# A change to a kernel

A Trainium2 kernel in raw Bass. Each change is traced through the code before it is run; then its result is given, and at the end why.

## The inputs

From the reference program:

~~~python
D_MODEL = 1024
BATCH = 1
SEQ = 1024
DEPTH = 1
CHUNK = 64
Q_BLOCK = 128
FOX_HEAD_DIM = 64
FOX_WIDTH = D_MODEL // 2
FOX_HEADS = FOX_WIDTH // FOX_HEAD_DIM
MLSTM_HEAD_DIM = 128
MLSTM_WIDTH = D_MODEL - FOX_WIDTH
MLSTM_HEADS = MLSTM_WIDTH // MLSTM_HEAD_DIM
MIX_WIDTH = FOX_WIDTH + MLSTM_WIDTH
CONV_WIDTH = 4
D_FF = 2816
N_MOD = 9
EPS = 1e-6
IN_SIZES = (FOX_WIDTH, FOX_WIDTH, FOX_WIDTH, FOX_HEADS,
            MLSTM_WIDTH, MLSTM_WIDTH, MLSTM_WIDTH, MLSTM_WIDTH, MLSTM_HEADS, MLSTM_HEADS)
IN_COLS = sum(IN_SIZES)
kernel_name = 'hymba_fox_mlstm_macaron_adaln'
_drawn_inputs = setup_inputs
def setup_inputs(seed: int = 0) -> dict:
    key = jax.random.key(seed)
    ks = jax.random.split(key, 20)
    f32 = jnp.float32
    def dense(k, shape, fan_in):
        return jax.random.normal(k, shape, f32) * fan_in ** -0.5
    def small(k, shape, s=0.02):
        return jax.random.normal(k, shape, f32) * s
    L = DEPTH
    return {
        'x': jax.random.normal(ks[0], (BATCH, SEQ, D_MODEL), f32),
        'c': jax.random.normal(ks[1], (BATCH, D_MODEL), f32),
        'w_ada': dense(ks[2], (L, D_MODEL, N_MOD * D_MODEL), D_MODEL),
        'b_ada': small(ks[3], (L, N_MOD * D_MODEL)),
        'w_ffn1_in': dense(ks[4], (L, D_MODEL, 2 * D_FF), D_MODEL),
        'w_ffn1_out': dense(ks[5], (L, D_FF, D_MODEL), D_FF),
        'w_mix_in': dense(ks[6], (L, D_MODEL, IN_COLS), D_MODEL),
        'b_fox_f': jnp.linspace(1.0, 5.0, FOX_HEADS, dtype=f32)[None] + small(ks[7], (L, FOX_HEADS), 0.1),
        'b_m_i': small(ks[8], (L, MLSTM_HEADS), 0.1),
        'b_m_f': jnp.linspace(3.0, 6.0, MLSTM_HEADS, dtype=f32)[None] + small(ks[9], (L, MLSTM_HEADS), 0.1),
        'w_conv': dense(ks[10], (L, CONV_WIDTH, 2 * MLSTM_WIDTH), CONV_WIDTH),
        'b_conv': small(ks[11], (L, 2 * MLSTM_WIDTH)),
        'g_mhn': 1.0 + small(ks[12], (L, MLSTM_WIDTH)),
        'w_mix_out': dense(ks[13], (L, MIX_WIDTH, D_MODEL), MIX_WIDTH),
        'w_ffn2_in': dense(ks[14], (L, D_MODEL, 2 * D_FF), D_MODEL),
        'w_ffn2_out': dense(ks[15], (L, D_FF, D_MODEL), D_FF),
        'g_final': 1.0 + small(ks[16], (D_MODEL,)),
    }
def setup_inputs(seed=0):
    import zlib
    import numpy as np
    out = dict(_drawn_inputs(seed))
    spreads = {}
    factors = {'b_m_i': 64.0, 'b_conv': 8.0, 'g_mhn': 24.86, 'g_final': 2.836}
    for name, (base, spread) in spreads.items():
        noise = np.random.default_rng([zlib.crc32(name.encode()), seed]).standard_normal(out[name].shape)
        drawn = base * np.exp(spread * noise) if base else spread * noise
        out[name] = jnp.asarray(drawn.astype(out[name].dtype))
    for name, factor in factors.items():
        out[name] = (out[name] * factor).astype(out[name].dtype)
    return out
~~~

## The kernel

This version passes the check below. Parts that the changes do not touch are left out, as marked.

~~~python
import math
from collections import namedtuple
from contextlib import ExitStack
import concourse.bass as bass
from concourse import mybir
F32 = mybir.dt.float32
F32R = mybir.dt.float32r
BF16 = mybir.dt.bfloat16
ALU = mybir.AluOpType
ACT = mybir.ActivationFunctionType
AX = mybir.AxisListType
P = 128
BANK = 512
EPS = 1e-6
NEG = -1e30
Part = namedtuple("Part", "sync gpsimd scalar vector tensor")
class Core:
    X, H_HI, H_LO = 0, 32, 64
# ... lines 19 to 22 left out
    G, U, ADA, SMALL, S_TEMP = 172, 180, 188, 199, 203.125
# ... lines 24 to 30 left out
        self.S, self.D = x.shape[1], x.shape[2]
        self.KD = self.D // P
        self.NS = self.S // P
        self.NH = self.S // BANK
        self.ident = self.sb("ident", [P, P])
# ... lines 36 to 41 left out
        self.bank = ctx.enter_context(nc.psum_tensor("bank", [P, 8, BANK], F32))
        self.mod_rows = nc.dram_tensor("mod_rows", (9 * self.D,), F32, kind="Internal").ap()
    def sb(self, name, shape, dt=F32, ctx=None):
        return (ctx or self.ctx).enter_context(self.nc.sbuf_tensor(name, shape, dt))
    def at(self, name, shape, kb, dt=F32):
        return self.nc.alloc_sbuf_tensor_at(name, shape, dt, offset=self.origin + int(kb * 1024))
# ... lines 48 to 59 left out
class Norm:
    def __init__(self, core, tag, shift, scale1, junk, xn, first_bank, places=None, dve_tiles=(5, 7),
                 all_dve=False, columns=None):
# ... lines 63 to 104 left out
    def scale(self, dve, t):
# ... lines 106 to 132 left out
        for half in range(2):
# ... lines 134 to 141 left out
    def keep_hi(self, act, t):
        for half in range(2):
# ... lines 144 to 149 left out
            for k in range(4):
                ins = act.activation(self._h(self.c.h_hi, t, half)[:, k, :], self._turned(t, half)[:, k, :], ACT.Identity,
                                     bias=self.columns[:, 4 * half + k:4 * half + k + 1])
            ins.then_inc(self.hi_done, 1)
    def keep_lo(self, dve, t):
        for half in range(2):
# ... lines 156 to 162 left out
            for k in range(4):
                ins = dve.scalar_tensor_tensor(h_lo[:, k, :], turned[:, k, :], self.columns[:, 4 * half + k:4 * half + k + 1],
                                               h_hi[:, k, :].bitcast(F32), ALU.add, ALU.subtract)
            ins.then_inc(self.lo_done, 1)
    def halve_act(self, act, t, hv):
        for half in range(2):
            turned, to = self._turned(t, half), hv.tile(t, half)
            act.wait_ge(self.turned, 2 * t + half + 1)
            if t < 4 or half:
                ins = act.copy(self._h(self.c.h_hi, t, half), turned)
            if t < 4 or not half:
                if t < 4:
                    ins.then_inc(self.hi_done, 1)
                ins = act.copy(to, turned)
            ins.then_inc(self.hi_done, 1)
    def halve_dve(self, dve, t, hv, stored):
        for half in range(2):
# ... lines 180 to 184 left out
            if t >= 4:
                cols = slice((t - 4) * P, (t - 3) * P)
# ... lines 187 to 200 left out
        for half in range(2):
# ... lines 202 to 209 left out
class HalvedInput:
# ... lines 211 to 214 left out
        at = lambda n, *a: core.at(f"{tag}_{n}", *a)
# ... lines 216 to 258 left out
    def cut_hi(self, act, op, ready=None):
        for k in range(4):
# ... lines 261 to 264 left out
            act.copy(self.hi(op, k), self.source(op, k)).then_inc(self.hi_done[op], 1)
    def cut_lo(self, eng, op, after=None, ks=range(4)):
# ... lines 267 to 302 left out
class InWeights:
# ... lines 304 to 308 left out
    def __init__(self, core, tag, buf, w_in, first, plain=False):
        self.c, self.buf, self.first, self.plain = core, buf, first, plain
# ... lines 311 to 388 left out
    def cut_hi(self, act, b, m, freed=None):
# ... lines 390 to 399 left out
        act.copy(self.hi(q), self.source(b, m)).then_inc(self.hi_done, 1)
# ... lines 401 to 407 left out
        c, KD, D = core, core.KD, core.D
# ... lines 409 to 422 left out
        at = [c.SMALL]
# ... lines 424 to 453 left out
class Start:
# ... lines 455 to 457 left out
    COLS, G = 896, 32
# ... lines 459 to 491 left out
    def wait_summed(self, eng, half, k, part=1):
# ... lines 493 to 502 left out
        KD, D = self.c.KD, self.c.D
# ... lines 504 to 550 left out
    def pool_part(self, pool):
        c = self.c
        pool.memset(c.ident[:, :], 0.0).then_inc(self.consts, 1)
        pool.wait_ge(self.consts, 1)
        pool.affine_select(out=c.ident[:, :], in_=c.ident[:, :], compare_op=ALU.not_equal,
                           fill=1.0, base=0, pattern=[[-1, P]], channel_multiplier=1).then_inc(self.consts, 1)
# ... lines 557 to 559 left out
        for t in range(c.NS):
            pool.wait_ge(self.squared, t + 1)
            pool.tensor_scalar(c.rms[:, 1, t:t + 1], c.rms[:, 0, t:t + 1], 1.0 / c.D, EPS,
                               ALU.mult, ALU.add).then_inc(self.rms_done, 1)
# ... lines 564 to 567 left out
    def pool_fold(self, pool):
        G, ident = self.G, self.c.ident
        quarter = lambda j: ident[:, j * G:(j + 1) * G]
        pool.tensor_tensor(self.fold[:, :], quarter(0), quarter(1), ALU.add).then_inc(self.consts, 1)
        for j in range(2, P // G):
            pool.wait_ge(self.consts, 3 + j)
            pool.tensor_tensor(self.fold[:, :], self.fold[:, :], quarter(j), ALU.add).then_inc(self.consts, 1)
# ... lines 575 to 582 left out
    def scale(self, act, t):
# ... lines 584 to 586 left out
        act.activation(self.xn[t % 2], self.c.xres[:, t, :], ACT.Copy,
                       scale=self.c.rms[:, 2, t:t + 1]).then_inc(self.xn_done, 1)
    def keep_high(self, act, t):
        act.wait_ge(self.turned, 2 * t + 2)
        act.copy(self.hv.tile(t, 1), self._turned_src(t, 1)).then_inc(self.kept_high, 1)
# ... lines 592 to 599 left out
        c, KD = self.c, self.c.KD
# ... lines 601 to 618 left out
        for half in range(2):
# ... lines 620 to 623 left out
    def pe_lead(self, pe):
        c, KD = self.c, self.c.KD
        pe.wait_ge(self.consts, 4)
        pe.wait_ge(self.small_loaded, 32)
        pe.transpose(c.bank[:, 0, 0:3 * KD], self.brow[:, :], c.ident[0:3 * KD, 0:3 * KD]).then_inc(self.b_turned, 1)
# ... lines 629 to 634 left out
    def pe_columns(self, pe, half, columns, vector, first, ks=range(4)):
        KD = self.c.KD
# ... lines 637 to 644 left out
        first = k == self.BY_PE[half][0]
# ... lines 646 to 653 left out
    def dve_sum(self, dve, half, k):
# ... lines 655 to 659 left out
        elif half == 0 and k == self.BY_DVE[0][-1]:
            self.wait_summed(dve, half, self.BY_DVE[half][n - 1])
            for part in range(2):
                cut = lambda t: t.rearrange("p (v n) -> p v n", v=2)[:, :, part * 2 * P:(part + 1) * 2 * P]
                dve.scalar_tensor_tensor(cut(acc), cut(piece), c_k, cut(acc), ALU.mult, ALU.add).then_inc(self.summed, 1)
        else:
            self.wait_summed(dve, half, self.BY_DVE[half][n - 1])
            dve.scalar_tensor_tensor(acc, piece, c_k, acc, ALU.mult, ALU.add).then_inc(self.summed, 1)
    def dve_lead(self, dve):
        c, KD = self.c, self.c.KD
# ... lines 670 to 677 left out
    def dve_cols(self, dve, half, part):
        KD = self.c.KD
        dve.wait_ge(self.cols_ready, 2 * half + part + 1)
        for v in range(2):
            r = v * KD + half * KD // 2 + 2 * part
            at = slice(r, r + 2)
            dve.scalar_tensor_tensor(self.mcol[:, at], self.c.bank[:, self.COLS_BANK[half][part], at], float(v),
                                     self.bcol[:, at], ALU.add, ALU.add).then_inc(self.cols_kept, 1)
        dve.wait_ge(self.cols_kept, 4 * half + 2 * part + 2)
    def dve_modulate(self, dve, k):
        if k == 0:
            dve.wait_ge(self.kept_high, 4)
        KD, piece, made = self.c.KD, self.hv.source(("b11", "b21")[k // 4], k % 4), (self.h_b11, self.h_b21)[k // 4]
        dve.tensor_scalar(piece, piece, self.mcol[:, KD + k:KD + k + 1], self.mcol[:, k:k + 1],
                          ALU.mult, ALU.add).then_inc(made, 1)
    def act_modulate(self, act, op, k):
        tiles, half = (4, 0) if op == "b11" else (self.c.NS, ("b12", "b22").index(op))
        KD, r, piece = self.c.KD, 4 * half + k, self.hv.source(op, k)
# ... lines 696 to 698 left out
        act.activation(piece, piece, ACT.Identity, scale=self.mcol[:, KD + r:KD + r + 1],
                       bias=self.mcol[:, r:r + 1]).then_inc({"b11": self.h_b11, "b12": self.h_b12, "b22": self.h_b22}[op], 1)
    def dve_rest(self, dve, b, k):
        c, last = self.c.KD * (b - 1) + k, self.c.KD - 1
# ... lines 703 to 708 left out
        else:
            dve.wait_ge(self.rest_summed, self.sums_by(c))
            dve.scalar_tensor_tensor(acc, self.rest_piece[c % 2], c_k, acc, ALU.mult, ALU.add).then_inc(self.rest_summed, 1)
# ... lines 712 to 738 left out
class PlainStep:
# ... lines 740 to 744 left out
    def cut_hi(self, act, op, k, ready):
        act.wait_ge(ready, k + 1)
        act.copy(self.hv.hi(op, k), self.hv.source(op, k)).then_inc(self.hv.hi_done[op], 1)
# ... lines 748 to 793 left out
        for bank, i in ((4, U2), (6, U3)):
# ... lines 795 to 842 left out
    def tensor(self, pe, p_ready):
        c, hv, w, st = self.c, self.hv, self.weights, self.start
        for half in range(2):
            for k in range(8):
# ... lines 847 to 859 left out
                for i in range(4):
# ... lines 861 to 865 left out
                    cols = slice(k % 4 * P, (k % 4 + 1) * P)
# ... lines 867 to 883 left out
class FfnOut:
    ORDER = ("p1", "p5", "p6", "p3", "p7", "p2", "p4")
    X = ("p1", "p6", "p7", "p4")
# ... lines 887 to 946 left out
        before = self.ORDER[self.ORDER.index(p) - 1] if p != "p7" else "p6"
# ... lines 948 to 952 left out
    def cut_hi(self, act, n):
# ... lines 954 to 957 left out
        act.copy(self.op(self.buf.a_hi, n), self.a_source(n)).then_inc(self.hi_done, 1)
# ... lines 959 to 962 left out
        act.copy(self.op(self.buf.w_hi, n), self.w_source(n)).then_inc(self.hi_done, 1)
# ... lines 964 to 970 left out
        last = range(len(self.items) - self.BY_TILE, len(self.items))
# ... lines 972 to 986 left out
    def multiply_tile(self, pe, n, i):
        p, j = self.items[n]
        at = self.ORDER.index(p)
        bank = (4 if p in self.X else 0) + i
# ... lines 991 to 993 left out
        cols = slice(i * P, (i + 1) * P)
        a_hi, a_lo = self.op(self.buf.a_hi, n)[:, cols], self.op(self.buf.a_lo, n)[:, cols]
        w_hi, w_lo = self.op(self.buf.w_hi, n), self.op(self.buf.w_lo, n)
        dst, first = self.c.bank[:, bank, :], j == 0 and p in self.FRESH
# ... lines 998 to 1001 left out
        at, d = self.ORDER.index(p), self.TARGET[p][1]
# ... lines 1003 to 1010 left out
    def add(self, dve, p, i):
        at, (h, d) = self.ORDER.index(p), self.TARGET[p]
# ... lines 1013 to 1016 left out
        dve.tensor_tensor(part, self.buf.tmp[:, e % 2, :], part, ALU.add).then_inc(self.added, 1)
# ... lines 1018 to 1030 left out
def ffn(core, tag, buf, halved, weights, w_out, spill, x_dram, gate_row, next_mod=None, g_final=None, out=None,
        start_in=None, after=None, lead=None):
    nc, KD, D, NS = core.nc, core.KD, core.D, core.NS
# ... lines 1034 to 1059 left out
        after.first_sems, after.last_sems = core.sems[:used_first], core.sems[used_first:]
# ... lines 1061 to 1073 left out
    def sync(sp):
# ... lines 1075 to 1144 left out
        else:
# ... lines 1146 to 1148 left out
            for t in range(4, NS):
                for half, done, n in ((1, half_scaled, t - 3), (0, norm.scaled, t + 1)):
                    cols = slice(half * BANK, (half + 1) * BANK)
                    sp.wait_ge(done, n)
                    sp.dma_start(out[0, t * P:(t + 1) * P, cols], core.xres[:, t, cols]).then_inc(stored, 16)
# ... lines 1154 to 1194 left out
    def scalar(act):
        def keep_s1(b, g):
# ... lines 1197 to 1202 left out
            act.copy(dst, core.bank[:, g, :]).then_inc(s1_kept, 1)
        def keep_sum(b, p, g, dst, kept, *free):
# ... lines 1205 to 1207 left out
            act.copy(dst, core.bank[:, BANK_OF[p] + g, :]).then_inc(kept, 1)
# ... lines 1209 to 1299 left out
    def vector(dve):
# ... lines 1301 to 1306 left out
        def sum_onto(b, p, g, src, dst, made):
            dve.wait_ge(p_ready, weights.after(b, p, g))
            dve.tensor_tensor(dst, core.bank[:, bank_of(b, p) + g, :], src, ALU.add).then_inc(made, 1)
# ... lines 1310 to 1555 left out
class Chain:
    def __init__(self, eng, sem):
        self.eng, self.sem, self.base, self.done, self.per = eng, sem, 0, 0, 0
    def at(self, i):
        if isinstance(i, int) and i == 0:
            self.start, self.per = self.done, 0
        elif self.per == 0:
            self.per = self.done - self.start
        if not (isinstance(i, int) and i == 0):
            self.base, self.done = i * self.per, self.start
    def leave(self, n):
        self.base, self.done = 0, self.start + n * self.per
    def __call__(self, ins):
        ins.then_inc(self.sem, 1)
        self.done += 1
        self.eng.wait_ge(self.sem, self.base + self.done)
class MixerStart:
    EARLY = 4
    GATES_BANK = (7, 2)
    def __init__(self, core, w_mix_in, b_fox_f, b_m_i, b_m_f, w_conv, b_conv, g_mhn):
        KD = core.KD
        FH, MH, TAPS = b_fox_f.shape[1], b_m_i.shape[1], w_conv.shape[1]
        NG = FH + 2 * MH
        self.core, self.biases, self.w_conv, self.b_conv, self.g_mhn = (core, (b_fox_f, b_m_i, b_m_f), w_conv,
                                                                        b_conv, g_mhn)
        self.w_in = w_mix_in.rearrange("a (k p) n -> (a p) k n", p=P)
        self.NG, self.FH, self.MH, self.TAPS, self.FW = NG, FH, MH, TAPS, core.D // 2
        sb = lambda n, *a: core.sb(f"mx_{n}", *a, ctx=self.ctx)
# ... lines 1584 to 1605 left out
    def w_cut_hi(self, act, slot, c, freed=None, is_gated=None, dst=None):
# ... lines 1607 to 1613 left out
        act.copy(dst, self.raw_w[:, slot, :]).then_inc(self.w_hi_done[slot], 1)
    def load(self, sp):
        FH, MH, NG, TAPS, FW, w_in = self.FH, self.MH, self.NG, self.TAPS, self.FW, self.w_in
# ... lines 1617 to 1620 left out
        with self.core.nc.allow_non_contiguous_dma(reason="16 gate columns"):
            sp.dma_start(self.gw_raw[:, :, 0:FH], w_in[:, :, COL_F:COL_F + FH]).then_inc(self.small_loaded, 16)
            sp.dma_start(self.gw_raw[:, :, FH:NG], w_in[:, :, COL_MG:COL_MG + 2 * MH]).then_inc(self.small_loaded, 16)
# ... lines 1624 to 1633 left out
    def cut_hi(self, act):
# ... lines 1635 to 1637 left out
        act.copy(self.gw[:, :, 0, :], self.gw_raw[:, :, :]).then_inc(self.gw_hi_done, 1)
# ... lines 1639 to 1672 left out
    def first_values(self, pe, t):
        c, tok = self.core, slice(t * P, (t + 1) * P)
        for k in range(self.EARLY):
            slot, cols = k // 2, slice(k % 2 * BANK, (k % 2 + 1) * BANK)
# ... lines 1677 to 1682 left out
def mixer(core, ms, w_mix_in, b_fox_f, b_m_i, b_m_f, w_conv, b_conv, g_mhn, w_mix_out,
          gate_row, x_spill):
    nc, KD, D, S, NS = core.nc, core.KD, core.D, core.S, core.NS
    FH, MH = b_fox_f.shape[1], b_m_i.shape[1]
    FW = D // 2
    HD = FW // FH
    MW = D - FW
    PAIRS = FH // 2
    TAPS = w_conv.shape[1]
    COL_Q, COL_K, COL_V, COL_F = 0, FW, 2 * FW, 3 * FW
    COL_MQ = COL_F + FH
    COL_MK, COL_MV, COL_MO, COL_MG = COL_MQ + MW, COL_MQ + 2 * MW, COL_MQ + 3 * MW, COL_MQ + 4 * MW
    NG = FH + 2 * MH
    NR = FH + MH
# ... lines 1697 to 1700 left out
    gate_rows = nc.dram_tensor("gate_rows", (NR * S,), F32, kind="Internal").ap()
# ... lines 1702 to 1706 left out
    sb = lambda n, *a: core.sb(f"mx_{n}", *a, ctx=ms.ctx)
    NCONST = (TAPS + 1) * 2 * MH + MH
    consts = sb("consts", [P, NCONST])
    mask_m = sb("mask_m", [P, P])
# ... lines 1711 to 1716 stand in the diff
    zrow_kept = s("zrow_kept")
    z_ready, z_done = s("z_ready"), s("z_done")
# ... lines 1719 to 1721 left out
    rows_turned, rows_kept, rows_stored = s("rows_turned"), s("rows_kept"), s("rows_stored")
# ... lines 1723 to 1729 left out
    pv_ready, y_done = s("pv_ready"), s("y_done")
# ... lines 1731 to 1733 left out
    max_done, args_done, weights_done = s("max_done"), s("args_done"), s("weights_done")
    conv_done, silu_done = s("conv_done"), s("silu_done")
    sig_done, sg_done = s("sig_done"), s("sg_done")
# ... lines 1737 to 1743 stand in the diff
    gate_loaded, gated = s("gate_loaded"), s("gated")
    x_spilled, wo_loaded, wo_gated = s("x_spilled"), s("wo_loaded"), s("wo_gated")
# ... lines 1746 to 1751 left out
    fsb = lambda n, *a: core.sb(f"mx_{n}", *a, ctx=fox)
# ... lines 1753 to 1759 left out
    esb = lambda n, *a: core.sb(f"mx_{n}", *a, ctx=early)
# ... lines 1761 to 1765 left out
    before = esb("before", [P, NS, FH])
    rows_in = esb("rows_in", [P, NR, NS])
    rows_out = esb("rows_out", [NR * NS, P])
# ... lines 1769 to 1779 left out
    yT_ml = core.sb("mx_yT_ml", [P, MH, S], ctx=late)
    mo = core.sb("mx_mo", [P, S], ctx=late)
    ml = ExitStack()
    msb = lambda n, *a: core.sb(f"mx_{n}", *a, ctx=ml)
# ... lines 1784 to 1787 left out
    mqT = msb("mqT", [P, S])
    mkT = msb("mkT", [P, NS * V1])
    kw = msb("kw", [P, NS * V1])
    dec = msb("dec", [P, S])
    arg = msb("arg", [P, 4, NS])
    mst = msb("mst", [P, NS + 1])
    tiny = msb("tiny", [P, 8, NS])
    sq_junk = msb("sq_junk", [P, P])
# ... lines 1796 to 1802 stand in the diff
    states = mkT[:, :].rearrange("p (c v) -> p c v", v=V1)
    o_all = kw[:, :].rearrange("p (c v) -> p c v", v=V1)
# ... lines 1805 to 1807 left out
    C_MV = (2 + PAIRS, 2 + PAIRS)
    C_M = (4 + PAIRS, 4 + PAIRS)
# ... lines 1810 to 1815 stand in the diff
        pool.tensor_tensor(lo, raw_w[:, slot, :], hi.bitcast(F32), ALU.subtract).then_inc(w_lo_done[slot], 1)
    def cut_y_lo(eng, k, done):
# ... lines 1818 to 1825 left out
    def token_product(pe, k, t, bank=None):
        slot, cols = k // 2 % 2, slice(k % 2 * BANK, (k % 2 + 1) * BANK)
        tok = slice(t * P, (t + 1) * P)
        return three(pe, core.bank[:, t, :] if bank is None else bank, core.h_hi[:, k, tok], core.h_lo[:, k, tok],
                     w_hi[:, slot, cols], w_lo[:, slot, cols], k == 0, k == KD - 1, bank is not None)
    def by_token(pe, c, ready, before, done_already, bank_of, ks=range(KD)):
# ... lines 1832 to 1844 left out
    def by_feature(pe, dst, slot, half, ks=range(KD)):
        tok = slice(half * BANK, (half + 1) * BANK)
        for k in ks:
            cols = slice(k * P, (k + 1) * P)
            mm = three(pe, dst, w_hi[:, slot, cols], w_lo[:, slot, cols],
# ... lines 1850 to 1858 left out
    BLOCK = [NS - 1 - n // 2 for n in range(PER)]
# ... lines 1860 to 1863 left out
        at = n % 2 * S if n // 2 % 2 == 0 else 2 * S + n % 2 * (S - P)
# ... lines 1865 to 1869 left out
    LONG = [sum((BLOCK[m] + 1) * P > BANK for m in range(n + 1)) for n in range(PER)]
    def sync(sp):
# ... lines 1872 to 1878 stand in the diff
            if not first:
                sp.wait_ge(logit_done, p * PER)
# ... lines 1881 to 1888 left out
        repeat(sp, PAIRS, fox_loads)
# ... lines 1890 to 1896 left out
        for h in range(MH):
# ... lines 1898 to 1902 left out
            if h == 0:
                sp.wait_ge(y_done, PAIRS * NS)
# ... lines 1905 to 1911 left out
            if h == 0:
                sp.wait_ge(x_spilled, NS * 16)
                sp.dma_start(gate_0[:, :], core.mod(gate_row)[:, 0:BANK]).then_inc(gate_loaded, 16)
# ... lines 1915 to 1917 left out
        sp.wait_ge(yf_done, PAIRS)
        for src, dst in ((yf_hi, core.h_hi), (yf_lo, core.h_lo)):
            sp.dma_start(dst[:, 0:PAIRS, 0:BANK].bitcast(F32), src[:, :, :].bitcast(F32)).then_inc(yf_moved, 16)
# ... lines 1921 to 1924 left out
    def gpsimd(pool):
        link = Chain(pool, pool_step)
        link(pool.memset(ones[:, :], 1.0))
        link(pool.affine_select(out=upper[:, :], in_=ones[:, :], compare_op=ALU.is_ge, fill=0.0,
                                base=0, pattern=[[1, P]], channel_multiplier=-1))
        link(pool.memset(mask_m[:, :], 0.0))
        pool.affine_select(out=mask_m[:, :], in_=mask_m[:, :], compare_op=ALU.is_ge, fill=NEG,
                           base=0, pattern=[[-1, P]], channel_multiplier=1).then_inc(pool_set, 1)
# ... lines 1933 to 1936 left out
        def mask_block(p, q):
            cols = cum_bc[:, :, BLOCK[2 * q] * P:(BLOCK[2 * q] + 1) * P]
# ... lines 1939 to 1942 left out
            pool.tensor_tensor(cols, cols, mask_m[:, :].unsqueeze(1).to_broadcast([P, 2, P]), ALU.subtract)\
# ... lines 1944 to 1949 left out
        repeat(pool, PAIRS, fox_cut)
# ... lines 1951 to 1954 left out
        def gate_wo(piece):
            w = wo_raw[:, piece, :].rearrange("p (k n) -> p k n", k=2)
            pool.tensor_tensor(w, w, gate_0[:, :].unsqueeze(1).to_broadcast([P, 2, BANK]), ALU.mult)\
# ... lines 1958 to 1961 left out
                               ALU.subtract).then_inc(wo_done, 1)
        def cut_yf(k):
# ... lines 1964 to 1969 stand in the diff
                pool.wait_ge(sp_done, h * 2 + 2)
                w_cut_lo(pool, *head_w(3 * h + 4))
# ... lines 1972 to 1984 left out
            if h == MH - 1:
                pool.wait_ge(sp_done, MH * 2)
                for k in range(PAIRS):
# ... lines 1988 to 1991 left out
            pool.tensor_tensor(tiny[:, 5, :], tiny[:, 4, :], core.neg_half[:, :], ALU.pow)\
                .then_inc(rpow_done, 1)
            pool.wait_ge(yb_done, h * 2 + 2)
    def scalar(act):
        link = Chain(act, act_step)
        flat = lambda t: t[:, :, :].rearrange("p k n -> p (k n)")
        for half in range(core.NH):
# ... lines 1999 to 2002 left out
        act.activation(flat(zneg), flat(zneg), ACT.Exp).then_inc(exp_done, 1)
        act.wait_ge(exp_done, 1)
        act.activation(flat(zneg), flat(zneg), ACT.Ln, bias=1.0).then_inc(ln_done, 1)
# ... lines 2006 to 2008 left out
        for t in range(0, NS, 2):
            act.wait_ge(v_ready, t + 1)
            act.copy(v_fox[:, t, :], ms.values_bank(t)).then_inc(v_kept_even, 1)
        w_cut_hi(act, 1, C_F[1], freed=(v_ready, NS))
        def keep_qk(p, g):
# ... lines 2014 to 2017 left out
            else:
                act.copy(fk_hi[:, half], qk_bank(p, g)).then_inc(fq_kept, 1)
# ... lines 2020 to 2027 left out
        def keep_pt(p, n, first):
# ... lines 2029 to 2032 left out
            act.copy(pt_of(n, 0, w), turned_bank(n, 0)[:, 0:w]).then_inc(pt_act, 1)
        def keep_rinv(p, q, first):
            act.wait_ge(pv_ready, p * NS + (q + 1))
            if not (first and q < 2):
                act.wait_ge(y_done, p * NS + (q - 1))
            act.copy(rinv[:, 2 + q % 2, :], core.bank[:, 6 + q % 2, P:2 * P]).then_inc(rinv_kept, 1)
# ... lines 2039 to 2068 left out
        act.wait_ge(y_done, PAIRS * NS)
# ... lines 2070 to 2074 left out
        def keep_x(h, g, first):
# ... lines 2076 to 2081 left out
            act.copy((pre_k, pre_q, mo)[g // 2][:, off:off + BANK], core.bank[:, g % 4, :])\
# ... lines 2083 to 2087 left out
        def keep_ml_hi(h):
            act.copy(core.h_hi[:, PAIRS + h, :], yT_ml[:, h, :]).then_inc(ml_hi, 1)
        def ml_body(h, first, last):
            link.at(h)
            bias = lambda c: consts[:, bass.ds(h + (TAPS * 2 * MH + c), 1)]
# ... lines 2093 to 2098 left out
            if not first:
                act.wait_ge(ybt_kept, h * 2)
            act.wait_ge(x_kept, h * X_PER + X_PER)
# ... lines 2102 to 2108 stand in the diff
                    act.activation(buf, buf, ACT.Silu, bias=bias(i * MH)).then_inc(silu_done, 1)
                    continue
                for half in range(2):
                    act.wait_ge(conv_done, h * 2 + 2 + half)
                    cols = buf[:, half * BANK:(half + 1) * BANK]
                    act.activation(cols, cols, ACT.Silu, bias=bias(i * MH)).then_inc(silu_done, 1)
            if h == 1:
                act.wait_ge(x_spilled, NS * 16)
                for k in range(PAIRS):
                    act.copy(yf_hi[:, k, :], yT_fox[:, k, 0:BANK]).then_inc(yf_hi_done, 1)
            if h == 2:
                for piece in range(2):
                    act.wait_ge(wo_gated, piece + 1)
                    act.copy(wo_hi[:, piece, :], wo_raw[:, piece, :]).then_inc(wo_hi_done, 1)
            if last:
                act.wait_ge(x_ready, MH * X_PER)
                for k in range(PAIRS):
                    act.copy(core.h_hi[:, k, BANK:S], yT_fox[:, k, BANK:S]).then_inc(y_hi, 1)
                for n in range(2, 4):
                    w_cut_hi(act, n % 2, C_O[n % 2], is_gated=(gated, n - 1))
            if not last:
# ... lines 2130 to 2139 stand in the diff
                keep_ml_hi(0)
            for j in range(NS):
                r, jj = j // 3, j % 3
# ... lines 2143 to 2145 left out
            for j in range(NS // 2 if last else NS):
                act.wait_ge(o_done, h * 3 + (j // 3 + 1))
                link(act.activation(sq_junk[:, :], o_all[:, j, 0:P], ACT.Square,
                                    accum_out=tiny[:, 0, j:j + 1]))
            n_sq = NS // 2 if last else NS
            act.activation(sq_junk[:, 0:n_sq], tiny[:, 0, 0:n_sq], ACT.Copy).then_inc(sq_done, 1)
# ... lines 2152 to 2158 left out
    def vector(dve):
        link = Chain(dve, dve_step)
# ... lines 2161 to 2164 left out
        dve.tensor_tensor(z[:, :, :], z_parts[:, :, 0, :],
                          gbias[:, :].unsqueeze(1).to_broadcast([P, NS, NG]), ALU.add).then_inc(z_done, 1)
        dve.wait_ge(z_done, 1)
        dve.tensor_tensor(z[:, :, :], z[:, :, :], z_parts[:, :, 1, :], ALU.add).then_inc(z_done, 1)
# ... lines 2169 to 2186 left out
        for t in range(1, NS):
            link(dve.tensor_tensor(before[:, t, :], before[:, t - 1, :], total[:, t - 1, 0:FH], ALU.add))
        link(dve.tensor_tensor(rows_in[:, 0:FH, :], gates(cum_in, 0, FH), gates(before, 0, FH), ALU.add))
        link(dve.tensor_tensor(rows_in[:, FH:NR, :], gates(z, FH, FH + MH), gates(cum_in, FH + MH, NG),
                               ALU.subtract))
        link(dve.tensor_copy(m_b[:, :, :], rows_in[:, FH:NR, :]))
        link(dve.tensor_copy(m_total[:, :, :], gates(total, FH + MH, NG)))
        dve.tensor_copy(m_cum[:, :, :], gates(cum_in, FH + MH, NG)).then_inc(rows_ready, 1)
# ... lines 2195 to 2197 left out
            dve.wait_ge(fq_kept, p * 4 + (QK_ORDER.index(g) + 1))
            dve.scalar_tensor_tensor(lo[:, half], qk_bank(p, g), (-float(HD) ** -0.5, 1.0)[g // 2],
                                     hi[:, half].bitcast(F32), ALU.mult, ALU.subtract).then_inc(fq_cut, 1)
# ... lines 2201 to 2206 stand in the diff
            w = (BLOCK[n] + 1) * P
            if n % 2 == 0:
                dve.wait_ge(cum_masked, p * NS + (n // 2 + 1))
# ... lines 2210 to 2214 left out
            dve.tensor_tensor_reduce(prob[:, n % RP, 0:w],
                                     core.bank[:, b:b + 2, :].rearrange("p b n -> p (b n)")[:, 0:w],
                                     cum_bc[:, HEAD[n], 0:w], 1.0, 3e38, ALU.add, ALU.min,
# ... lines 2218 to 2233 left out
        def normalise(p, q):
            dve.wait_ge(rinv_kept, p * NS + (q + 1))
            i = BLOCK[2 * q]
            dve.tensor_tensor(yT_fox[:, bass.ds(p, 1), i * P:(i + 1) * P].rearrange("p a s -> p (a s)"),
                              core.bank[:, 6 + q % 2, 0:P], rinv[:, 2 + q % 2, :], ALU.mult).then_inc(y_done, 1)
        def fox_body(p, first, last):
# ... lines 2240 to 2257 left out
            if not last:
                logits(p + 1, 0, False)
# ... lines 2260 to 2265 stand in the diff
        link(dve.memset(v_ml[:, :, :, P:V1], 1.0))
        link(dve.memset(pre_q[:, 0:TAPS - 1], 0.0))
        link(dve.memset(pre_k[:, 0:TAPS - 1], 0.0))
        link(dve.memset(mst[:, 0:1], 0.0))
# ... lines 2270 to 2273 left out
        chunks = lambda t: t.rearrange("p (c s) -> p c s", s=P)
        def keep_y(h, banks):
            for half in range(2):
                dve.wait_ge(ybt_ready, h * 2 + (half + 1))
                cols = slice(half * BANK, (half + 1) * BANK)
                dve.tensor_tensor(yT_ml[:, bass.ds(h, 1), cols].rearrange("p a s -> p (a s)"),
                                  core.bank[:, banks[half], :], sg[:, cols], ALU.mult)\
                    .then_inc(ybt_kept, 1)
        def ml_body(h, first, last):
            link.at(h)
            if not first:
                dve.wait_ge(num_ready, h * 3)
# ... lines 2286 to 2306 stand in the diff
                dve.wait_ge(x_kept, h * X_PER + (4 - 2 * i))
                for w in range(TAPS):
# ... lines 2309 to 2311 left out
                    elif w < TAPS - 1:
                        link(dve.scalar_tensor_tensor(dst, src[:, w:w + S], tap, dst, ALU.mult, ALU.add))
                    elif not (last and i == 0):
                        dve.scalar_tensor_tensor(dst, src[:, w:w + S], tap, dst, ALU.mult, ALU.add)\
                            .then_inc(conv_done, 1)
                    else:
                        for a in range(0, S, BANK):
                            dve.scalar_tensor_tensor(dst[:, a:a + BANK], src[:, w + a:w + a + BANK], tap,
                                                     dst[:, a:a + BANK], ALU.mult, ALU.add).then_inc(conv_done, 1)
# ... lines 2321 to 2326 left out
            dve.wait_ge(weights_done, h * 2 + 2)
# ... lines 2328 to 2341 left out
            dve.memset(states[:, 0, :], 0.0).then_inc(state_done, 1)
            for j in range(NS - 1):
                dve.wait_ge(u_ready, h * 3 + (j // 3 + 1))
                dve.wait_ge(state_done, h * NS + (j + 1))
                dve.scalar_tensor_tensor(states[:, j + 1, :], states[:, j, :], arg[:, 0, j:j + 1],
                                         core.bank[:, 4 + j // 3, (j % 3) * V1:(j % 3 + 1) * V1],
                                         ALU.mult, ALU.add).then_inc(state_done, 1)
            if h == MH - 2:
                gate_out(ms, dve, gate_0, 2, C_O).then_inc(gated, 1)
            for r in range(3):
                j0, j1 = 3 * r, min(3 * r + 3, NS)
                dve.wait_ge(inter_kept, h * NS + j1)
                dve.tensor_tensor(o_all[:, j0:j1, :], o_all[:, j0:j1, :],
                                  core.bank[:, (5, 7, 5)[r], 0:(j1 - j0) * V1]
                                  .rearrange("p (c v) -> p c v", v=V1), ALU.add).then_inc(o_done, 1)
# ... lines 2357 to 2366 left out
            if h == MH - 2:
                gate_out(ms, dve, gate_0, 3, C_O).then_inc(gated, 1)
# ... lines 2369 to 2380 left out
            if last:
                for half in range(2):
                    cols = slice(half * BANK, (half + 1) * BANK)
                    dve.wait_ge(ml_hi, 1)
                    dve.tensor_tensor(core.h_lo[:, PAIRS, cols], yT_ml[:, 0, cols],
                                      core.h_hi[:, PAIRS, cols].bitcast(F32), ALU.subtract).then_inc(ml_lo, 1)
                    dve.wait_ge(ybt_ready, h * 2 + half + 1)
                    dve.tensor_tensor(yT_ml[:, h, cols], core.bank[:, 5, :], sg[:, cols], ALU.mult).then_inc(y_kept, 1)
        for h in range(MH):
            ml_body(h, h == 0, h == MH - 1)
    def tensor(pe):
# ... lines 2392 to 2421 left out
        def project_q0(p, first, ks):
            if ks[0] == 0 and not first:
                pe.wait_ge(y_done, p * NS)
# ... lines 2425 to 2440 left out
        pe.transpose(core.bank[0:NR * NS, 6, 0:P], rows_in[:, :, :].rearrange("p r t -> p (r t)"),
                     core.ident[:, :]).then_inc(rows_turned, 1)
        project_qk(0, 2)
        def scores(p, q, first):
            i = BLOCK[2 * q]
            w, rows = (i + 1) * P, slice(i * P, (i + 1) * P)
            heads = [slice(e * HD, (e + 1) * HD) for e in range(2)]
# ... lines 2448 to 2454 stand in the diff
                pe.wait_ge(logit_done, p * PER + 2 * q)
            for b in range((w + BANK - 1) // BANK):
# ... lines 2457 to 2464 left out
        def turn_prob(p, n, first):
# ... lines 2466 to 2473 left out
            for j in range(i + 1):
                mm = pe.transpose(turned_bank(n, j // 4)[:, (j % 4) * P:(j % 4 + 1) * P],
                                  prob[:, n % RP, j * P:(j + 1) * P], core.ident[:, :])
            mm.then_inc(pt_ready, 1)
        def values(p, q, first):
# ... lines 2479 to 2482 left out
            if not (first and q < 2):
                pe.wait_ge(y_done, p * NS + (q - 1))
# ... lines 2485 to 2490 left out
        def turn_rinv(p, q):
            bank = core.bank[:, 6 + q % 2, :]
            pe.wait_ge(rinv_made, p * NS + (q + 1))
            pe.transpose(bank[:, P:2 * P], rinv[:, q % 2, :], core.ident[:, :]).then_inc(pv_ready, 1)
# ... lines 2495 to 2498 left out
        def fox_body(p, first, last):
# ... lines 2500 to 2531 left out
            turn_rinv(p, NS - 1)
            if not last:
# ... lines 2534 to 2539 stand in the diff
            if k == 0 and t in (0, 4):
                if t == 0:
                    pe.wait_ge(logit_done, PAIRS * PER)
                else:
                    pe.wait_ge(y_done, PAIRS * NS)
        by_token(pe, C_MV, v_ready, mv_waits, lambda k, t: k < 4 and t in (1, 3), lambda t: core.bank[:, t, :])
        def project(h, g, ks=range(KD)):
            slot, c = head_w(3 * h + g // 2)
            if g % 2 == 0:
                pe.wait_ge(w_lo_done[slot], c + 1)
            if g >= 4:
                pe.wait_ge(x_kept, h * X_PER + (g - 3))
            elif h > 0:
                pe.wait_ge(x_kept, h * X_PER - (g == 0))
            mm = by_feature(pe, core.bank[:, g % 4, :], slot, g % 2, ks)
            if ks[-1] == KD - 1:
                mm.then_inc(x_ready, 1)
# ... lines 2557 to 2567 left out
        def project_q_rest(h):
            slot, c = head_w(3 * h + 1)
            pe.wait_ge(w_lo_done[slot], c + 1)
            for k in range(KD):
                cols = slice(k * P, (k + 1) * P)
                if k >= AHEAD:
                    pe.matmul(core.bank[:, 2, :], w_hi[:, slot, cols], core.h_hi[:, k, 0:BANK], start=False,
                              stop=False, skip_group_check=True)
                    pe.matmul(core.bank[:, 2, :], w_hi[:, slot, cols], core.h_lo[:, k, 0:BANK], start=False,
                              stop=False, skip_group_check=True)
                mm = pe.matmul(core.bank[:, 2, :], w_lo[:, slot, cols], core.h_hi[:, k, 0:BANK], start=False,
                               stop=(k == KD - 1), skip_group_check=True)
            mm.then_inc(x_ready, 1)
# ... lines 2581 to 2593 left out
        def out_fox(k, tiles=(2, 3, 0, 1)):
            pe.wait_ge(wo_done, k // 2 + 1)
            pe.wait_ge(yf_done, k + 1)
            for t in tiles:
                if k == 0 and t < 2:
                    pe.wait_ge(x_kept, MH * X_PER - 1 + t)
                tok, cols = slice(t * P, (t + 1) * P), slice(k % 2 * BANK, (k % 2 + 1) * BANK)
                three(pe, core.bank[:, t, :], yf_hi[:, k, tok], yf_lo[:, k, tok],
                      wo_hi[:, k // 2, cols], wo_lo[:, k // 2, cols], k == 0, False)
        def out_fox_late(t, ks=range(PAIRS)):
            for k in ks:
                pe.wait_ge(y_lo_pool, k + 1)
                tok, cols = slice(t * P, (t + 1) * P), slice(k % 2 * BANK, (k % 2 + 1) * BANK)
                three(pe, core.bank[:, t, :], core.h_hi[:, k, tok], core.h_lo[:, k, tok],
                      wo_hi[:, k // 2, cols], wo_lo[:, k // 2, cols], k == 0, False)
        def ml_body(h, first, last):
            c_of = lambda j: slice(j * P, (j + 1) * P)
# ... lines 2611 to 2613 left out
            project(h, 5)
            if not last:
                project(h + 1, 0)
            else:
                pe.wait_ge(x_kept, MH * X_PER - 2)
                out_fox(0)
                out_fox(1)
            if not last:
                project(h + 1, 1, range(KD - 2))
            else:
                out_fox(2)
# ... lines 2625 to 2627 left out
            for j in range(NS):
                mm = pe.transpose(core.bank[:, 4 + j // 4, c_of(j % 4)], mkT[:, c_of(j)], core.ident[:, :])
                if j % 4 == 3:
                    mm.then_inc(kt_ready, 1)
            if not last:
                project_q_high(h + 1)
            pe.wait_ge(silu_done, h * 2 + 2)
# ... lines 2635 to 2641 stand in the diff
            for j in range(NS - 1):
                if j in (0, 3):
                    pe.wait_ge(kw_done, h * 2 + 2)
                if j == 6:
                    pe.wait_ge(sp_done, h * 2 + 1)
                mm = pe.matmul(core.bank[:, 4 + j // 3, (j % 3) * V1:(j % 3 + 1) * V1], kw_c[:, c_of(j)],
                               v_ml[:, j, bass.ds(h, 1), :].rearrange("p a v -> p (a v)"),
                               start=True, stop=True)
# ... lines 2650 to 2673 stand in the diff
                    pe.wait_ge(o_done, h * 3 + 1)
                for j in range(3 * r, min(3 * r + 3, NS)):
                    cols = slice((j % 3) * V1, (j % 3 + 1) * V1)
                    pe.matmul(core.bank[:, num_b, cols], dec[:, c_of(j)],
                              v_ml[:, j, bass.ds(h, 1), :].rearrange("p a v -> p (a v)"),
                              start=True, stop=True)
                    mm = pe.matmul(core.bank[:, int_b, cols], mqT[:, c_of(j)], states[:, j, :],
                                   start=True, stop=True)
                mm.then_inc(num_ready, 1)
            if not last:
                project(h + 1, 3, range(2, KD))
# ... lines 2685 to 2703 left out
class OutProjection:
# ... lines 2705 to 2730 left out
    def at(self, n):
        return n % 2, self.C_O[n % 2] + n // 2 - 1
    def sync(self, sp):
        ms, NS = self.ms, self.c.NS
# ... lines 2735 to 2764 left out
        ms, norm, weights, NS = self.ms, self.norm, self.weights, self.c.NS
# ... lines 2766 to 2789 left out
    def scalar(self, act, keep_s1):
        ms, norm, NS, KD = self.ms, self.norm, self.c.NS, self.c.KD
        self.wait_recycled(act)
        act.wait_ge(self.kept.y_kept, 2)
        act.copy(self.c.h_hi[:, KD - 1, :], self.yT_ml[:, KD // 2 - 1, :]).then_inc(self.y_hi, 1)
# ... lines 2795 to 2815 left out
        norm, NS, KD = self.norm, self.c.NS, self.c.KD
# ... lines 2817 to 2847 left out
    def tensor(self, pe, product):
        c, ms, NS, KD = self.c, self.ms, self.c.NS, self.c.KD
        def left_half(k, t):
            slot, cols = k // 2 % 2, slice(k % 2 * BANK, (k % 2 + 1) * BANK)
# ... lines 2852 to 2895 left out
        NS, norm, made = self.c.NS, self.norm, self.hv.made
# ... lines 2897 to 2904 left out
def gate_out(ms, eng, gate, n, C_O):
# ... lines 2906 to 2908 left out
    cols = gate[:, dh * BANK:(dh + 1) * BANK]
# ... lines 2910 to 2935 left out
        core = Core(nc, ctx, x)
# ... lines 2937 to 2972 left out
~~~

## The check

Each version is built for the chip and then run in the instruction-level simulator with its race detector on. The run must end, and the outputs must be finite and agree with the reference within bounds. A version can fail by a data race, a semaphore race, a deadlock, NaN or inf, wrong values, a read of memory that it has not written, or a refusal by the build. The simulator fills memory that was never written with NaN and refuses most reads of bytes that still belong to an earlier tile.

## Change 1, to the kernel above

~~~diff
--- before.py
+++ after.py
@@ -1711,6 +1711,7 @@
     m_total = sb("m_total", [P, MH, NS])
     m_cum = sb("m_cum", [P, MH, NS])
     m_b = sb("m_b", [P, MH, NS])
+    m_max = sb("m_max", [P, MH * NS])
     yT_fox = sb("yT_fox", [P, PAIRS, S])
     s = lambda n: core.sem(f"mx_{n}")
     pool_set = s("pool_set")
@@ -1737,7 +1738,8 @@
     kt_ready, kw_done = s("kt_ready"), s("kw_done")
     qk_ready, sp_done = s("qk_ready"), s("sp_done")
     u_ready, state_done = s("u_ready"), s("state_done")
-    spt_ready, spt_kept = s("spt_ready"), s("spt_kept")
+    max_turned, max_kept = s("max_turned"), s("max_kept")
+    late_mask_set = s("late_mask_set")
     num_ready, inter_kept, o_done = s("num_ready"), s("inter_kept"), s("o_done")
     sq_done, var_done, rpow_done = s("sq_done"), s("var_done"), s("rpow_done")
     yb_done, ybt_ready, ybt_kept = s("yb_done"), s("ybt_ready"), s("ybt_kept")
@@ -1796,7 +1798,7 @@
     ml.close()
     late.close()
     gate = mo
-    gate_0 = core.at("mx_gate_0", [P, BANK], 204.375)
+    gate_0 = core.at("mx_gate_0", [P, BANK], 204.5)
     yf_hi, yf_lo = core.at("mx_yf_hi", [P, PAIRS, BANK], 0, F32R), core.at("mx_yf_lo", [P, PAIRS, BANK], 8, F32R)
     wo_hi, wo_lo = core.at("mx_wo_hi", [P, 2, 2 * BANK], 16, F32R), core.at("mx_wo_lo", [P, 2, 2 * BANK], 24, F32R)
     wo_raw = core.at("mx_wo_raw", [P, 2, 2 * BANK], 24)
@@ -1810,6 +1812,7 @@
     C_O = (C_M[0] + 3 * MH // 2, C_M[1] + 3 * MH // 2)
     X_PER = 6
     OUT_LATE = (7, 4)
+    max_turned_bank = core.bank[:, 6, 2 * P:2 * P + NR * NS]
     def w_cut_lo(pool, slot, c, hi=None, lo=None):
         hi, lo = (w_hi[:, slot, :], w_lo[:, slot, :]) if hi is None else (hi, lo)
         pool.wait_ge(w_hi_done[slot], c + 1)
@@ -1872,7 +1875,7 @@
         sp.wait_ge(recycled, 1)
         for slot, col in ((0, COL_Q), (1, COL_K)):
             w_load(sp, slot, C_F[slot], w_in[:, :, col:col + P])
-        sp.wait_ge(rows_kept, 1)
+        sp.wait_ge(rows_kept, 2)
         sp.dma_start(gate_rows.rearrange("(r n) -> r n", n=P), rows_out[:, :]).then_inc(rows_stored, 16)
         sp.wait_ge(rows_stored, 16)
         def fox_loads(p, first, last):
@@ -1964,6 +1967,11 @@
             pool.wait_ge(yf_hi_done, k + 1)
             pool.tensor_tensor(yf_lo[:, k, :], yT_fox[:, k, 0:BANK], yf_hi[:, k, :].bitcast(F32),
                                ALU.subtract).then_inc(yf_done, 1)
+        pool.wait_ge(y_done, PAIRS * NS)
+        pool.memset(mask_m[:, :], 0.0).then_inc(late_mask_set, 1)
+        pool.wait_ge(late_mask_set, 1)
+        pool.affine_select(out=mask_m[:, :], in_=mask_m[:, :], compare_op=ALU.is_ge, fill=-NEG,
+                           base=0, pattern=[[1, P]], channel_multiplier=-1).then_inc(late_mask_set, 1)
         for h in range(MH):
             if h < MH - 1:
                 w_cut_lo(pool, *head_w(3 * h + 3))
@@ -2102,7 +2110,10 @@
             act.activation(sg[:, :], mo[:, :], ACT.Sigmoid).then_inc(sig_done, 1)
             act.wait_ge(args_done, h + 1)
             act.activation(arg[:, :, :], arg[:, :, :], ACT.Exp).then_inc(weights_done, 1)
-            act.activation(dec[:, :], dec[:, :], ACT.Exp).then_inc(weights_done, 1)
+            for j in range(NS):
+                cols = dec[:, j * P:(j + 1) * P]
+                ins = act.activation(cols, cols, ACT.Exp, bias=m_b[:, h, j:j + 1], scale=-1.0)
+            ins.then_inc(weights_done, 1)
             for i, buf in ((1, mkT[:, 0:S]), (0, mqT[:, :])):
                 act.wait_ge(conv_done, h * 2 + (2 - i))
                 if not (last and i == 0):
@@ -2130,10 +2141,6 @@
                 keep_x(h + 1, 0, False)
                 keep_x(h + 1, 1, False)
                 w_cut_hi(act, *head_w(3 * h + 5), freed=(x_ready, h * X_PER + 8))
-            for half in range(2):
-                act.wait_ge(spt_ready, h * 2 + (half + 1))
-                act.copy(dec[:, half * BANK:(half + 1) * BANK], core.bank[:, (7, 4)[half], :])\
-                    .then_inc(spt_kept, 1)
             if not last:
                 keep_x(h + 1, 2, False)
             else:
@@ -2201,6 +2208,9 @@
         cut_qk(0, QK_ORDER[0])
         dve.wait_ge(rows_turned, 1)
         dve.tensor_copy(rows_out[:, :], core.bank[0:NR * NS, 6, 0:P]).then_inc(rows_kept, 1)
+        dve.wait_ge(rows_kept, 1)
+        mlstm_rows = rows_out[FH * NS:, :]
+        dve.tensor_tensor_scan(mlstm_rows, mlstm_rows, mlstm_rows, NEG, ALU.max, ALU.max).then_inc(rows_kept, 1)
         for g in QK_ORDER[1:3]:
             cut_qk(0, g)
         def logits(p, n, first):
@@ -2260,6 +2270,8 @@
                 logits(p + 1, 1, False)
         logits(0, 0, True)
         logits(0, 1, True)
+        dve.wait_ge(max_turned, 1)
+        dve.tensor_copy(m_max[:, :], max_turned_bank[:, FH * NS:]).then_inc(max_kept, 1)
         repeat(dve, PAIRS, fox_body)
         link.leave(PAIRS)
         dve.wait_ge(y_done, PAIRS * NS)
@@ -2286,21 +2298,22 @@
             head = lambda t: t[:, bass.ds(h, 1), :].rearrange("p a c -> p (a c)")
             prev = mst[:, 0:NS]
             dve.wait_ge(b_loaded, h * 16 + 16)
-            link(dve.tensor_reduce(tiny[:, 1, :], chunks(dec[:, :]), AX.X, ALU.max))
-            link(dve.tensor_tensor_scan(mst[:, 1:NS + 1], tiny[:, 1, :], head(m_total), 0.0, ALU.max, ALU.add))
-            link(dve.tensor_tensor(tiny[:, 1, :], tiny[:, 1, :], prev, ALU.max))
+            ends = chunks(dec[:, :])[:, :, P - 1]
+            link(dve.tensor_tensor_scan(mst[:, 1:NS + 1], ends, head(m_total), 0.0, ALU.max, ALU.add))
+            link(dve.tensor_tensor(tiny[:, 1, :], ends, prev, ALU.max))
             link(dve.tensor_tensor(arg[:, 0, :], prev, tiny[:, 1, :], ALU.subtract))
             link(dve.tensor_tensor(arg[:, 1, :], head(m_b), tiny[:, 1, :], ALU.subtract))
-            link(dve.tensor_tensor(chunks(dec[:, :]), chunks(dec[:, :]),
-                                   mask_m[:, :].unsqueeze(1).to_broadcast([P, NS, P]), ALU.add))
-            link(dve.tensor_reduce(tiny[:, 2, :], chunks(dec[:, :]), AX.X, ALU.max))
-            link(dve.tensor_tensor(tiny[:, 2, :], tiny[:, 2, :], prev, ALU.max))
+            if first:
+                dve.wait_ge(max_kept, 1)
+                dve.wait_ge(late_mask_set, 2)
+            link(dve.tensor_tensor(tiny[:, 2, :], m_max[:, h * NS:(h + 1) * NS], prev, ALU.max))
             link(dve.tensor_tensor(arg[:, 2, :], prev, tiny[:, 2, :], ALU.subtract))
             link(dve.scalar_tensor_tensor(arg[:, 3, :], head(m_cum), -1.0, tiny[:, 2, :],
                                           ALU.mult, ALU.subtract))
-            dve.tensor_tensor(chunks(dec[:, :]), chunks(dec[:, :]),
-                              tiny[:, 2, :].unsqueeze(2).to_broadcast([P, NS, P]), ALU.subtract)\
-                .then_inc(args_done, 1)
+            for j in range(NS):
+                cols = dec[:, j * P:(j + 1) * P]
+                ins = dve.scalar_tensor_tensor(cols, cols, prev[:, j:j + 1], mask_m[:, :], ALU.max, ALU.add)
+            ins.then_inc(args_done, 1)
             if not first:
                 keep_y(h - 1, (7, 4))
             for i, src, dst in ((1, pre_k, mkT[:, 0:S]), (0, pre_q, mqT[:, :])):
@@ -2448,7 +2461,7 @@
             if q == 0:
                 pe.wait_ge(fq_cut, p * 4 + 3)
                 if first:
-                    pe.wait_ge(rows_kept, 1)
+                    pe.wait_ge(rows_kept, 2)
             if BLOCK[2 * q] == NS // 2 - 1:
                 pe.wait_ge(fq_cut, p * 4 + 4)
             if not (first and q == 0):
@@ -2534,6 +2547,7 @@
                 scores(p + 1, 0, False)
         project_q0(0, True, range(2))
         scores(0, 0, True)
+        pe.transpose(max_turned_bank, rows_out[:, :], core.ident[0:NR * NS, 0:NR * NS]).then_inc(max_turned, 1)
         for p in range(PAIRS):
             fox_body(p, p == 0, p == PAIRS - 1)
         def mv_waits(k, t):
@@ -2635,7 +2649,7 @@
             for j in range(NS):
                 if last and j == NS // 2:
                     pe.wait_ge(silu_done, h * 2 + 3)
-                mm = pe.matmul(core.bank[:, 6 + j // 4, c_of(j % 4)], mqT[:, c_of(j)], mkT[:, c_of(j)],
+                mm = pe.matmul(core.bank[:, 6 + j // 4, c_of(j % 4)], mkT[:, c_of(j)], mqT[:, c_of(j)],
                                start=True, stop=True)
                 if j % 4 == 3:
                     mm.then_inc(qk_ready, 1)
@@ -2650,24 +2664,14 @@
                 if j in (2, 5, 6):
                     mm.then_inc(u_ready, 1)
             pe.wait_ge(sp_done, h * 2 + 2)
-            for half in range(2):
-                if half:
-                    pe.wait_ge(state_done, h * NS + 4)
-                for j in range(4 * half, 4 * half + 4):
-                    mm = pe.transpose(core.bank[:, (7, 4)[half], c_of(j % 4)], dec[:, c_of(j)], core.ident[:, :])
-                mm.then_inc(spt_ready, 1)
-                if not last:
-                    if half == 0:
-                        project(h + 1, 1, range(KD - 2, KD))
-                    else:
-                        project_q_rest(h + 1)
-                else:
-                    out_fox(3, ((2, 3), (0, 1))[half])
+            if not last:
+                project(h + 1, 1, range(KD - 2, KD))
+                project_q_rest(h + 1)
+            else:
+                out_fox(3)
             pe.wait_ge(state_done, h * NS + NS)
             for r in range(3):
                 num_b, int_b = ((5, 6), (7, 4), (5, 6))[r]
-                if r == 0:
-                    pe.wait_ge(spt_kept, h * 2 + 2)
                 if r == 2:
                     if not last:
                         project(h + 1, 3, range(2))
~~~

### Trace

1. Hunks in order.
   - New SBUF tensor `m_max` [128, 32].
   - Semaphores `spt_ready` and `spt_kept` go; `max_turned`, `max_kept` and `late_mask_set` come.
   - `gate_0` moves from 204.375 to 204.5 KiB.
   - `max_turned_bank` names bank 6, columns 256 to 351.
   - The store of `rows_out` waits for `rows_kept` 2.
   - Pool rebuilds `mask_m` after `y_done`.
   - ACT's exp of `dec` becomes eight activations with bias `m_b` and scale -1; its `spt` copies go.
   - DVE scans rows 64 to 95 of `rows_out`, copies `m_max`, and computes `dec` differently.
   - PE waits for `rows_kept` 2 in `scores`, adds one transpose, swaps the operands of the qk matmul, and loses the `spt` transposes.

2. Shapes. FH = 8, MH = 4, NS = 8, so NR*NS = 96 and FH*NS = 64. `rows_out[FH*NS:, :]` is partitions 64 to 95, a legal start, with all operands in one quadrant. The existing scan call has the order out, data0, data1, initial, op0, op1; the new one matches it. It gives state = max(max(state, b), b), starting at -1e30. Each partition is one (head, chunk), so this is the running maximum M inside a chunk, restarted per chunk. The in-place element is read before its own write. The preceding copy is closed by `dve.wait_ge(rows_kept, 1)`.

3. Who else wants the old rows? The DMA now stores M in the mLSTM rows. The raw b survives in `m_b`, copied from `rows_in` before the transpose. Both `rows_kept` waiters shown take 2, so neither meets an unscanned row. The Fox rows, partitions 0 to 63, do not change.

4. The new transpose. Its input is [96, 128], its identity [96, 96], its output [128, 96] in bank 6, which holds at most 512 columns. PE passed `rows_kept` 2 inside `scores(0, 0, True)`. Column r*8 + t is head r, chunk t, so `[:, 64:]` is 32 columns in the order h*8 + j, which is how DVE indexes `m_max`. DVE's PSUM read with an SBUF destination is legal.

5. Does bank 6 hold anything live? `mv_waits` frees banks 0 to 3 by `logit_done` and banks 4 to 7 by `y_done`, so scores sit in 0 to 3 and turned probabilities and values in 4 to 7. Values use 6 + q%2. The open group from `project_q0(0, True, range(2))` is the danger: a start flag in its bank would clear its written-bits over the whole 2 KiB bank, as the Trainium skill's "PSUM — Partial Sum Buffer" states. Its bank is in lines left out. It waits for `y_done` at p*NS, the last value block, q = 7, whose bank is 7. That points to bank 7, but does not prove it.

6. Can `values(0, 0)` write bank 6 before DVE has copied `m_max`? No direct `max_kept` wait exists on PE. BLOCK[0] = 7 makes w = 1024, so two turned banks must be kept. ACT's `keep_pt` shows bank part 0 only, and the other part appears to be DVE's, behind the `m_max` copy in DVE order. The wait in `values` is left out, so this rests on that split.

7. Is `rows_out` still its own memory at the transpose? It lives in `early`; the closing line is left out, and `late` tensors are only written after Fox. If Fox's later tensors reused `early`, `logits` could overwrite it. The printed lines do not show that overlap.

8. Deadlock at the start? DVE does cuts, `rows_kept` 2, more cuts, logits 0 and 1, then `max_turned`. PE does scores and the transpose with nothing between. No cycle. ACT is not involved.

9. Mask. `pattern=[[1, P]], channel_multiplier=-1` keeps 0 where column >= partition and fills 1e30 elsewhere. Pool waits for all 32 `y_done`, hence after its own mask uses, and puts a semaphore between memset and select. Could that wait starve Fox? Pool's Fox cuts come earlier in its program. DVE waits for `late_mask_set` 2 before its first read of the new mask.

10. Algebra. `dec` holds M_q along the free axis in every partition. `ends` is its column 127, the chunk maximum that `tensor_reduce` gave. `tiny[2]` = max(M_q, prev), taken by token. DVE forms max(M_q, prev_j) + mask; ACT gives exp(b_key - that), 0 where key > query. This is the old weight, transposed to [key, query]. All reads of `ends` finish under `link` before `dec` is overwritten.

11. Product. lhsT = `mkT`, rhs = `mqT` gives [key, query], matching `dec`. In the last head, j = 4 still waits for `silu_done` 3, and that half concerns `mqT` chunks 4 to 7. The numerator matmul uses `dec` as lhsT, so its output is [query, V], as before with the turned copy.

12. What did the removed waits guard? PE has `sp_done` h*2+2 before reading `dec`, so both halves of the product have landed. At r = 0 it writes banks 5 and 6: state reads of 4, 5 and 6 are closed by `state_done` h*8+8. Bank 7, qk's upper half, is closed by `sp_done` h*2+2, and bank 4 by `state_done`. At r = 2, `o_done` h*3+1 follows both the DVE read of bank 5 and, through `inter_kept`, ACT's read of bank 6.

13. ACT now goes from `keep_x(h+1, 1)` to `keep_x(h+1, 2)`. The latter needs `project_q_rest`, which PE issues after `sp_done` 2; its weights need Pool's `w_cut_lo` of 3h+4, also after `sp_done` 2. No cycle. For the last head `out_fox(3)` issues tiles 2, 3, 0, 1, the same work.

14. Chains. DVE loses three links and gains none conditional on `first`; `per` is measured from head 0 and remains equal for later heads. ACT's links are unchanged. The args loop increments `args_done` only at its eighth instruction, on an in-order queue; so does the exp loop. The next `dec` load must already wait for the numerator matmuls; the line is left out.

15. Space: `m_max` is 128 bytes, and `gate_0` moves up exactly 0.125 KiB, ending at 206.5 KiB from the origin. Later tensors of the stack shift by the same 128 bytes. The total cannot be formed. One net semaphore is added.

16. Weighing. The arithmetic closes in every orientation, and the removed waits are replaced by `sp_done` and `state_done`. The riskiest new access is bank 6 between `scores(0, 0)` and the first values; DVE's program order closes it through the unseen keep of the second turned half. The open `project_q0` group is the second doubt. The forecast is a pass, with a PSUM or `rows_out` overlap as the main alternative.

Verdict before the run: it passes the check (chance of passing: 78 in 100).

### Result

The version passed the check.

## Why change 1 passed

A near version failed with a data race:

~~~text
RaceCondition: Single-core race (core 0)
WRITE(mx_sq_junk) without proper synchronization with prior op WRITE(mx_gate_0_117) that updates f1_g11_done to 16, but this WRITE only waited on f1_g11_done >= 0 since its last clear or decrement (11 increments before that are not counted). The prior op is SDMA packets on HWDGE queue of SP (qSPDynamicHW) engines 0,1,2,3,4,5,6,7,8,9,10,11,12,13,14,15 (#429 on engine 0).
[cut]
~~~

From that version to this one:

~~~diff
--- before.py
+++ after.py
@@ -1799,5 +1799,5 @@
     late.close()
     gate = mo
-    gate_0 = core.at("mx_gate_0", [P, BANK], 204.375)
+    gate_0 = core.at("mx_gate_0", [P, BANK], 204.5)
     yf_hi, yf_lo = core.at("mx_yf_hi", [P, PAIRS, BANK], 0, F32R), core.at("mx_yf_lo", [P, PAIRS, BANK], 8, F32R)
     wo_hi, wo_lo = core.at("mx_wo_hi", [P, 2, 2 * BANK], 16, F32R), core.at("mx_wo_lo", [P, 2, 2 * BANK], 24, F32R)
~~~

The easiest break is placement. `gate_0` is put at a fixed address by `core.at`, while `sq_junk`, the last tensor of the `ml` stack, goes wherever the allocations before it end. The new `m_max = sb("m_max", [P, MH * NS])` takes 32 × 4 = 128 bytes per partition, 0.125 KiB, and stands before them. `gate_0 = core.at("mx_gate_0", [P, BANK], 204.5)` moves the fixed buffer by the same 0.125 KiB.

The near version differs only in keeping 204.375. Its message names `WRITE(mx_sq_junk)` against the DMA write of `mx_gate_0`. The likely pair is ACT's Square into `sq_junk` and SP's load `sp.dma_start(gate_0[:, :], ...)`, issued in head 0's pass; ACT has no wait on that load before the Square. The likely overlap is the last bytes of `sq_junk`; its address is not printed.

The deciding rule comes from code and message: a buffer at a fixed offset does not follow the stack, and two writers of shared bytes need an ordering. At 204.5 the run shows no such pair. The dropped `spt` waits are covered by `pe.wait_ge(sp_done, h * 2 + 2)` and `pe.wait_ge(state_done, h * NS + NS)`.

On a chip. No chip run of this version is shown, and a pass in the simulator leaves that open.

The trace in hindsight. The forecast was right. Step 15 held the deciding numbers: `m_max` is 128 bytes and `gate_0` moves 0.125 KiB. It did not say which buffer would otherwise be overlapped, and step 16 ranked bank 6 as "The riskiest new access", with `gate_0` not mentioned; the near version shows that the placement was the tight spot. Recounted, two steps misstate ACT's part. Step 8 says "ACT is not involved", but DVE's cuts wait for `fq_kept`, which ACT's `act.copy(fk_hi[:, half], qk_bank(p, g)).then_inc(fq_kept, 1)` raises, and PE's scores wait for those cuts. Step 13 takes ACT straight from `keep_x(h + 1, 1, False)` to `keep_x(h + 1, 2, False)`, but `w_cut_hi(act, *head_w(3 * h + 5), freed=(x_ready, h * X_PER + 8))` stands between them. Neither slip changes the forecast. Step 5 (bank of the open `project_q0` group), step 6 (who keeps the second turned half), step 7 (memory of `rows_out`) and step 14 (the next `dec` load) rested on left-out lines or a guess. The pass settles these doubts for the simulator's run only.

To carry over. When a change adds a stack-allocated SBUF tensor to a kernel that also has buffers at fixed offsets, add its bytes to every later stack tensor and check each one against each fixed buffer live at the same time.
